# A change to a kernel

A Trainium2 kernel in raw Bass. Each change is traced through the code before it is run; then its result is given, and at the end why.

## The inputs

From the reference program:

~~~python
D_MODEL = 1024
BATCH = 1
SEQ = 256
DEPTH = 2
PLE_DIM = 256
FOX_HEADS = 8
FOX_HEAD_DIM = 64
FOX_WIDTH = FOX_HEADS * FOX_HEAD_DIM
Q_BLOCK = 128
POOL_WINDOWS = (2, 4, 8, 16)
POOL_GROUPS = 4
POOL_GROUP_DIM = 128
POOL_WIDTH = POOL_GROUPS * POOL_GROUP_DIM
GDN_HEADS = 4
GDN_HEAD_DIM = 128
GDN_WIDTH = GDN_HEADS * GDN_HEAD_DIM
GDN_CONV = 4
GDN_CHUNK = 64
N_BRANCHES = 3
IN_SPLITS = (3 * FOX_WIDTH, FOX_HEADS, POOL_WIDTH, 3 * GDN_WIDTH, GDN_HEADS, GDN_HEADS, GDN_WIDTH, N_BRANCHES * D_MODEL)
IN_WIDTH = sum(IN_SPLITS)
PEER_HEADS = 8
PEER_KEYS = 128
PEER_N_EXPERTS = PEER_KEYS * PEER_KEYS
PEER_QUERY_DIM = 256
PEER_HALF = PEER_QUERY_DIM // 2
PEER_TOPK = 16
PEER_TOKEN_BLOCK = 128
DEEPNORM_ALPHA = (2 * DEPTH) ** 0.25
DEEPNORM_BETA = (8 * DEPTH) ** -0.25
LN_EPS = 1e-5
RMS_EPS = 1e-6
L2_EPS = 1e-6
kernel_name = "hybrid_fox_pool_gdn_peer_deepnorm"
_drawn_inputs = setup_inputs
def setup_inputs(seed: int = 0) -> dict:
    key = jax.random.key(seed)
    ks = jax.random.split(key, 26)
    f32 = jnp.float32
    nrm = lambda k, shape, s: jax.random.normal(k, shape, f32) * s
    dt = jnp.exp(jax.random.uniform(ks[9], (DEPTH, GDN_HEADS), f32, math.log(1e-3), math.log(1e-1)))
    return {
        "x": nrm(ks[0], (BATCH, SEQ, D_MODEL), 1.0),
        "p": nrm(ks[1], (DEPTH, BATCH, SEQ, PLE_DIM), 1.0),
        "w_in": nrm(ks[2], (DEPTH, D_MODEL, IN_WIDTH), D_MODEL ** -0.5),
        "fox_fb": 3.0 + nrm(ks[3], (DEPTH, FOX_HEADS), 0.5),
        "pool_w": nrm(ks[4], (DEPTH, POOL_GROUPS, POOL_GROUP_DIM, POOL_GROUP_DIM), POOL_GROUP_DIM ** -0.5),
        "pool_scale": 1.0 + nrm(ks[5], (DEPTH, POOL_WIDTH), 0.1),
        "gdn_conv": nrm(ks[6], (DEPTH, GDN_CONV, 1, 3 * GDN_WIDTH), GDN_CONV ** -0.5),
        "gdn_a_log": jnp.log(jax.random.uniform(ks[7], (DEPTH, GDN_HEADS), f32, 1.0, 16.0)),
        "gdn_dt_bias": dt + jnp.log(-jnp.expm1(-dt)),
        "gdn_norm": 1.0 + nrm(ks[8], (DEPTH, GDN_HEAD_DIM), 0.05),
        "w_branch": nrm(ks[10], (DEPTH, N_BRANCHES, FOX_WIDTH, D_MODEL), FOX_WIDTH ** -0.5),
        "w_out": nrm(ks[11], (DEPTH, D_MODEL, D_MODEL), D_MODEL ** -0.5 * DEEPNORM_BETA),
        "ln1_g": 1.0 + nrm(ks[12], (DEPTH, D_MODEL), 0.05),
        "ln1_b": nrm(ks[13], (DEPTH, D_MODEL), 0.02),
        "peer_wq": nrm(ks[14], (DEPTH, D_MODEL, PEER_HEADS * PEER_QUERY_DIM), D_MODEL ** -0.5),
        "peer_k1": nrm(ks[15], (DEPTH, PEER_HEADS, PEER_KEYS, PEER_HALF), PEER_HALF ** -0.5),
        "peer_k2": nrm(ks[16], (DEPTH, PEER_HEADS, PEER_KEYS, PEER_HALF), PEER_HALF ** -0.5),
        "peer_u": nrm(ks[17], (DEPTH, PEER_N_EXPERTS, D_MODEL), D_MODEL ** -0.5),
        "peer_v": nrm(ks[18], (DEPTH, PEER_N_EXPERTS, D_MODEL), DEEPNORM_BETA),
        "ple_gate": nrm(ks[19], (DEPTH, D_MODEL, D_MODEL), D_MODEL ** -0.5),
        "ple_proj": nrm(ks[20], (DEPTH, PLE_DIM, D_MODEL), PLE_DIM ** -0.5 * DEEPNORM_BETA),
        "ln2_g": 1.0 + nrm(ks[21], (DEPTH, D_MODEL), 0.05),
        "ln2_b": nrm(ks[22], (DEPTH, D_MODEL), 0.02),
    }
def setup_inputs(seed=0):
    import zlib
    import numpy as np
    out = dict(_drawn_inputs(seed))
    spreads = {}
    factors = {}
    for name, (base, spread) in spreads.items():
        noise = np.random.default_rng([zlib.crc32(name.encode()), seed]).standard_normal(out[name].shape)
        drawn = base * np.exp(spread * noise) if base else spread * noise
        out[name] = __import__('jax').numpy.asarray(drawn.astype(out[name].dtype))
    for name, factor in factors.items():
        out[name] = (out[name] * factor).astype(out[name].dtype)
    return out
~~~

## The kernel

This version passes the check below. Parts that the changes do not touch are left out, as marked.

~~~python
import itertools
from contextlib import ExitStack
import numpy as np
import concourse.bass as bass
from concourse import mybir
F32 = mybir.dt.float32
F32R = mybir.dt.float32r
U32 = mybir.dt.uint32
ALU = mybir.AluOpType
ACT = mybir.ActivationFunctionType
AX_X = mybir.AxisListType.X
P = 128
D = 1024
KT = D // P
T = 256
NB = T // P
DEPTH = 2
# ... lines 18 to 24 left out
EH, KEYS, TOPK = 8, 128, 16
NE = KEYS * KEYS
# ... lines 27 to 32 left out
PIECE = 1024
RAWS, HIS = 7, 6
# ... lines 35 to 45 left out
Q_PW = Q_WS + KT * 16
Q_PT = Q_PW + 512
NPARAM = Q_PT + 2 * T
RING = 8
# ... lines 50 to 57 stand in the diff
    s += [("smallT",), ("pool", 0), ("pool", 1), ("small", 0), ("small", 1), ("softplus",)]
    s += [("gdn", 0, 0), ("gdn", 0, 1), ("cum", 0), ("cum", 1), ("cumT",)]
    s += [("gdn", 1, 0), ("gdn", 1, 1), ("gbc", 0), ("gbc", 1)]
# ... lines 61 to 75 left out
        chain.append([(k, lev, c) for k in (("ty", "uy") if lev < LEVELS - 1 else ("uy",)) for c in range(2)])
# ... lines 77 to 90 left out
        s += chain[i] if i < len(chain) else []
        s += fill[i] if i < len(fill) else []
    s += tail
# ... lines 94 to 117 stand in the diff
def group_list():
    g = []
    for kind in ("pool", "gdn0", "gdn1", "gdn2", "fq", "fk", "fv"):
        if kind in ("fq", "fk"):
            g.append(([(kind, 0), (kind, 1)], True, [None, (kind, 0), None, (kind, 1)]))
# ... lines 123 to 128 left out
    for kind, n in (("gate", 0), ("gate", 1), ("br", 0), ("br", 1), ("gate", 2), ("br", 2)):
        if kind == "gate":
            g += [([(kind, n, c, 0), (kind, n, c, 1)], True, [None, None, None, (kind, n, c, 1)]) for c in range(n == 0, 2)]
        else:
            g.append(([(kind, n, c, b) for c in range(2) for b in range(2)], True, [None, (kind, n, 0, 1), None, (kind, n, 1, 1)]))
    g += [([("out", c, 0), ("out", c, 1)], True, [None, None, None, ("out", c, 1)]) for c in range(2)]
# ... lines 135 to 155 stand in the diff
        late = st[len(st) // 2] if lo else st[0]
# ... lines 157 to 185 stand in the diff
            return ctx.enter_context(nc.sbuf_tensor(name, [P, cols], dt))
        def sem(name):
            return ctx.enter_context(nc.semaphore(name))
        cst = sb("cst", NCONST)
        par = sb("par", NPARAM)
        lnr = sb("lnr", 2 * D)
        h = sb("h", NB * D).rearrange("p (b d) -> p b d", b=NB)
        def two_ways(name, cols):
            with nc.sbuf_tensor(name + "_r", [P, cols], F32R) as rounded:
                pass
            return sb(name, cols), rounded
        hidden, hidden_r = two_ways("hidden", 2 * KT * T)
# ... lines 198 to 204 stand in the diff
        def at(off, n):
            return arena[:, off:off + n]
# ... lines 207 to 235 left out
        DT = at(5120, 512).rearrange("p (b n) -> p b n", b=2)
        osq = at(20492, 512)
# ... lines 238 to 244 stand in the diff
        scs = scs_flat.rearrange("p (b l n) -> p b l n", b=2, l=16)
        sl = at(14336, 256).rearrange("p (s n) -> p s n", s=2)
# ... lines 247 to 249 left out
        top, posf, idxf, texp = (at(14784 + 16 * i, 16) for i in range(4))
        eq = at(14848, TOPK * NCAND).rearrange("p (k c) -> p k c", k=TOPK)
        diag = at(17760, 512).rearrange("p (i n) -> p i n", i=4)
        emb_gate = at(18272, 2048).rearrange("p (b d) -> p b d", b=2)
# ... lines 254 to 282 left out
        after = cst[:, C_AFTER:C_AFTER + P]
# ... lines 284 to 296 left out
            return ap.unsqueeze(1).broadcast_to([ap.shape[0], n, ap.shape[1]])
        ident_in, consts_in, consts_back, out_sent = sem("ident_in"), sem("consts_in"), sem("consts_back"), sem("out_sent")
# ... lines 299 to 306 stand in the diff
        dve_step, act_step = sem("dve_step"), sem("act_step")
        sp_neg, sp_exp, sp_one, sp_ln, logs_ready = (sem(n) for n in ("sp_neg", "sp_exp", "sp_one", "sp_ln", "logs_ready"))
        ecum_ready, dt_ready, conv_ready, silu_ready = (sem(n) for n in ("ecum_ready", "dt_ready", "conv_ready", "silu_ready"))
        sq_ready, ss_ready, rs_ready = (sem(n) for n in ("sq_ready", "ss_ready", "rs_ready"))
        u_init, x1_ready, x_ready = (sem(n) for n in ("u_init", "x1_ready", "x_ready"))
        fmax_ready, fexp_ready = sem("fmax_ready"), sem("fexp_ready")
# ... lines 313 to 319 stand in the diff
        idx_staged, wts_staged = sem("idx_staged"), sem("wts_staged")
        dot_ready, dot_used, diag_ready, row_used = (sem(n) for n in ("dot_ready", "dot_used", "diag_ready", "row_used"))
        acc_filled, acc_drained, base_ready = sem("acc_filled"), sem("acc_drained"), sem("base_ready")
# ... lines 323 to 329 left out
        def filled(L, step):
            b, use = place(L, step)
            return bank_filled[b], use + 1
        def drained(L, step):
            b, use = place(L, step)
            return bank_drained[b], use + 1
        def dense_consts(L):
            return (consts_back, 16 * L) if L else (consts_in, 16)
# ... lines 338 to 345 stand in the diff
                return wide_filled, 2 * L + step[1] + 1
            if step is None:
# ... lines 348 to 360 stand in the diff
            return row_used, RING + (L + 1) * NB * RANKS - 4
        def first_group(L):
            return [(L, (0, j)) for j in range(len(GROUPS[0][2]))] if L < DEPTH else []
        HI_STEPS = [st for st in FILLS if st[0] in ("hT", "mT", "poolmix", "foT", "oT")]
# ... lines 365 to 376 left out
        @block.sync
        def _(sp):
# ... lines 379 to 390 stand in the diff
                sp.dma_start(raw[:, n % RAWS, 0:cols], weights[L * len(PIECES) + PIECES.index(piece)][:, 0:cols]).then_inc(piece_in[n % RAWS], 16)
            for b in range(NB):
                sp.wait_ge(h2_ready, (DEPTH - 1) * NB + b + 1)
                sp.dma_start(out[b * P:(b + 1) * P, :], h[:, b, :]).then_inc(out_sent, 16)
            sp.wait_ge(out_sent, 16 * NB)
        @block.gpsimd
        def _(pool):
            pool.dma_start(par[:, :], params[0]).then_inc(params_in, 16)
            pool.sem_inc(row_used, RING)
            for L in range(DEPTH):
                for step in STEPS:
                    kind = step[0]
                    if step == ("hT", 0, 0):
                        pool.wait_ge(small_hi_ready, L + 1)
                        nc.gpsimd.tensor_tensor(w_small[:, 1, :], par[:, Q_WS:Q_WS + KT * 16], w_small[:, 0, :].bitcast(F32), ALU.subtract).then_inc(small_lo_ready, 1)
# ... lines 406 to 410 left out
                    if step == ("gbc", 1):
                        pool.wait_ge(cum_out, 16 * (L + 1))
                        if L:
                            pool.wait_ge(h2_ready, NB * L)
                        every = cum_rows[L].unsqueeze(0)
                        pool.dma_start(cdiag, every[:, :, 0:P].broadcast_to([P, FH, P])).then_inc(cdiag_in, 16)
                        pool.dma_start(ckeys, every.broadcast_to([P, FH, T])).then_inc(ckeys_in, 16)
# ... lines 418 to 420 left out
                        nc.gpsimd.tensor_tensor(ckeys[:, :, P:T], ckeys[:, :, P:T], each(cmask, FH), ALU.add).then_inc(cmask_added, 1)
                    if kind == "y" and step[2] and step[1] < LEVELS - 1:
                        pool.wait_ge(*dense_consts(L))
                        for c in range(2):
# ... lines 425 to 445 stand in the diff
                    if kind == "row":
                        _, r, i = step
                        n = r * TOPK + i
# ... lines 449 to 457 stand in the diff
                    if kind == "experts":
                        b = step[1]
                        n0 = (L * NB + b) * RANKS
                        with pool.Fori(0, EH) as r:
                            for i in range(TOPK):
                                pool.wait_ge(row_used, r * TOPK + (n0 + i + 1))
                                pool.nop(nofuse=True)
                                if i % HALF == 0:
                                    pool.wait_ge(idx_ready, r * 2 + (2 * (L * NB + b) * EH + i // HALF + 1))
                                    pool.nop(nofuse=True)
                                if i % RING == 0:
                                    nc.gpsimd.tensor_copy(stage[:, i:i + RING], idxu[:, bass.ds(r * TOPK + (b * RANKS + i), RING)]).then_inc(idx_staged, 1)
                                    pool.wait_ge(idx_staged, r * 2 + (L * 2 * EH + i // RING + 1))
                                    pool.nop(nofuse=True)
                                nc.gpsimd.indirect_dma_start(
                                    slots[i % RING][:, :], None, experts[:, :],
                                    bass.IndirectOffsetOnAxis(stage[:, i:i + 1], 0)).then_inc(slot_in[i % RING], 16)
                    if kind == "ln2" and step[1] == 1 and L + 1 < DEPTH:
                        pool.wait_ge(*filled(L, ("pp", 1, 1)))
                        pool.wait_ge(*last_rows(L))
# ... lines 478 to 481 left out
        def _(pe):
            mm, tp = nc.tensor.matmul, nc.tensor.transpose
            pe.wait_ge(ident_in, 16)
            def split(L, g, j):
                n = split_number(L, (g, j))
                pe.wait_ge(*lo_ready(L, (g, j)))
# ... lines 488 to 494 stand in the diff
            def mm3(dst, left, right, start, stop):
                mm(dst, left[0], right[0], start=start, stop=False)
                mm(dst, left[0], right[1], start=False, stop=False)
                return mm(dst, left[1], right[0], start=False, stop=stop)
            def token_major(L, g, pieces, src, blocks, kt, uses):
                for j in pieces:
# ... lines 501 to 507 left out
                    if uses and j != pieces[-1]:
                        read(L, g, j, last)
            def first_query(L, ps, b):
                for i in range(2):
                    w = whole(L, GROUP_OF["wq0", b], i)
                    for k in range(KT):
# ... lines 514 to 522 stand in the diff
                read(L, g, i, last)
                return last
            def feature_half(L, g, ps, j, i):
                w = split(L, g, j)
                for k in range(KT):
                    last = mm3(ps[:, i * T:(i + 1) * T], [x[:, k * P:(k + 1) * P] for x in w], [hT[:, i2, k, :] for i2 in range(2)], k == 0, k == KT - 1)
                read(L, g, j, last)
                return last
            def feature_major(L, g, ps, p):
                feature_half(L, g, ps, 2 * p, 0)
                return feature_half(L, g, ps, 2 * p + 1, 1)
            def gate_piece(L, g, j, blocks):
                w = split(L, g, j)
                for ps, b in blocks:
                    for i in range(2):
# ... lines 538 to 543 stand in the diff
                    kind = step[0]
                    if kind == "row":
                        _, r, i = step
                        n = r * TOPK + i
                        if n == 0:
                            if L:
                                pe.wait_ge(h2_ready, L * NB)
# ... lines 551 to 561 left out
                    if kind == "experts":
# ... lines 563 to 568 left out
                        def weigh(r, i, ends):
# ... lines 570 to 573 left out
                            last.then_inc(acc_filled if ends else row_used, 1)
# ... lines 575 to 587 left out
                    if kind == "pgw":
                        _, c, j = step
                        blocks = []
                        for b in range(2):
                            bk, use = place(L, ("pg", c, b))
# ... lines 593 to 599 stand in the diff
                        continue
                    if kind == "wide":
                        _, i, j = step
# ... lines 603 to 605 left out
                        if j == 3:
                            ends[1].then_inc(wide_filled, 1)
# ... lines 608 to 615 left out
                    blocks = [(ps, step[-1])]
                    if both and step[-1]:
                        ends[1].then_inc(bank_filled[bk], 1)
# ... lines 619 to 628 left out
                    if kind in ("hT", "h1T"):
                        _, b, q = step
                        if kind == "h1T":
                            pe.wait_ge(h1_ready, L * NB + b + 1)
                        elif L:
                            pe.wait_ge(h2_ready, (L - 1) * NB + b + 1)
# ... lines 635 to 638 left out
                    elif kind == "smallT":
                        pe.wait_ge(small_lo_ready, L + 1)
                        for b in range(2):
                            for q in range(2):
                                pe.wait_ge(*drained(L, ("hT", b, q)))
# ... lines 644 to 651 left out
                    elif kind == "wq0":
                        for q in range(2):
                            pe.wait_ge(*drained(L, ("h1T", step[1], q)))
# ... lines 655 to 792 left out
                    elif kind == "fo":
                        _, b, hp = step
                        pe.wait_ge(*drained(L, ("pt", b, hp)))
# ... lines 796 to 816 left out
                    elif kind == "out":
                        _, c, b = step
                        for b2 in range(2) if both else (b,):
                            for q in range(2):
                                pe.wait_ge(*drained(L, ("mT", b2, q)))
                        token_major(L, g, range(4), hT, blocks, KT, both or b == 1)
                        last = ends[b]
# ... lines 824 to 830 stand in the diff
                        _, c, b = step
                        pT = par[:, Q_PT:Q_PT + 2 * T].rearrange("p (k t) -> p k t", k=2)
                        w = whole(L, g, c)
                        for k in range(2):
                            last = mm(ps, pT[:, k, b * P:(b + 1) * P], w[:, k * 512:(k + 1) * 512], start=k == 0, stop=k == 1)
# ... lines 836 to 839 left out
        def _(act):
            AC = nc.scalar.activation
            links = [0]
            def link(ins, r=None):
                links[0] += 1
                ins.then_inc(act_step, 1)
                act.wait_ge(act_step, links[0] if r is None else r * ROW_LINKS + links[0])
# ... lines 847 to 853 left out
            def split_hi(L, piece):
                n = split_number(L, piece)
                act.wait_ge(*loaded(L, piece))
# ... lines 857 to 862 stand in the diff
                for step in STEPS:
                    kind = step[0]
                    for piece in split_at(L, step):
                        split_hi(*piece)
                    if step == ("hT", 0, 0):
                        act.wait_ge(params_in, 16 * (L + 1))
                        AC(w_small[:, 0, :], par[:, Q_WS:Q_WS + KT * 16], ACT.Copy).then_inc(small_hi_ready, 1)
# ... lines 870 to 877 left out
                    if kind == "wide_out":
                        act.wait_ge(wide_filled, 2 * L + step[1] + 1)
                        for b in range(NB):
                            AC((first_gate if step[1] else zs)[:, b, :], acc[:, b * 512:(b + 1) * 512], ACT.Copy).then_inc(wide_drained, 1)
                        continue
                    if kind == "late":
                        act.wait_ge(wide_drained, NB * (2 * L + 2))
                        AC(zs, zs, ACT.Silu).then_inc(late_ready, 1)
# ... lines 886 to 899 stand in the diff
                    if kind == "softplus":
                        act.wait_ge(sp_neg, L + 1)
# ... lines 902 to 919 left out
                    if kind == "texp":
                        act.wait_ge(top_ready, L * 2 * EH + step[1] + 1)
                        AC(texp, texp, ACT.Exp).then_inc(texp_ready, 1)
                        continue
                    if kind == "row":
# ... lines 925 to 933 left out
                        act.wait_ge(row_used, n0 + n + RING - 3)
                        AC(diag[:, i % 4, :], ident, ACT.Copy, scale=gw[:, i:i + 1]).then_inc(diag_ready, 1)
                        if i in ((6, 13) if r == 0 else (12,)):
                            act.wait_ge(top_ready, g0 + (r + AHEAD if i > 6 else 1) + 1)
                            AC(texp, texp, ACT.Exp).then_inc(texp_ready, 1)
                        continue
                    if kind == "experts":
# ... lines 941 to 943 left out
                        def head(r, beside, looped=True):
                            act.wait_ge(wts_ready, r + (g0 + 1))
                            act.nop(nofuse=True)
                            AC(wst[:, :], wts[:, bass.ds(r * TOPK + b * RANKS, TOPK)], ACT.Copy).then_inc(wts_staged, 1)
                            act.wait_ge(wts_staged, r + (L * EH + 1))
                            act.nop(nofuse=True)
                            for i in range(TOPK):
# ... lines 951 to 956 left out
                                act.wait_ge(row_used, r * TOPK + (n0 + i + RING - 3))
                                act.nop(nofuse=True)
                                AC(diag[:, i % 4, :], ident, ACT.Copy, scale=gw[:, i:i + 1]).then_inc(diag_ready, 1)
                                if i == 12 and beside == "select":
                                    act.wait_ge(top_ready, r + (g0 + AHEAD + 1))
                                    act.nop(nofuse=True)
                                    AC(texp, texp, ACT.Exp).then_inc(texp_ready, 1)
# ... lines 964 to 990 left out
                    if kind == "tr":
                        _, k3, b = step
                        if k3 < 2:
                            n = L * 4 + b * 2 + k3 + 1
                            act.wait_ge(*filled(L, step))
# ... lines 996 to 1094 left out
        def _(dve):
            TT, TS, STT, CP = nc.vector.tensor_tensor, nc.vector.tensor_scalar, nc.vector.scalar_tensor_tensor, nc.vector.tensor_copy
            links = [0]
            def link(ins, r=None):
                links[0] += 1
                ins.then_inc(dve_step, 1)
                dve.wait_ge(dve_step, links[0] if r is None else r * SELECT_LINKS + links[0])
                if r is not None:
                    dve.nop(nofuse=True)
            def numbers(L, g, half, r):
                ks = slice(half * HALF, (half + 1) * HALF)
# ... lines 1106 to 1111 left out
                TS(idxu[:, bass.ds(g * TOPK + half * HALF, HALF)], idxf[:, ks], float(L * NE), None, ALU.add).then_inc(idx_ready, 1)
            def select_head(L, g, r=None):
# ... lines 1114 to 1151 left out
                TS(texp, top, top[:, 0:1], None, ALU.subtract).then_inc(top_ready, 1)
# ... lines 1153 to 1160 left out
                TS(wts[:, bass.ds(g * TOPK, TOPK)], texp, trec[:, 0:1], None, ALU.mult).then_inc(wts_ready, 1)
# ... lines 1162 to 1168 left out
            def norm(src, r, b, n, ready):
# ... lines 1170 to 1172 left out
                STT(h[:, b, :], r, rstd[:, 0:1], lnr[:, D:2 * D], ALU.mult, ALU.add).then_inc(ready, 1)
# ... lines 1174 to 1177 left out
            def split_lo(L, piece):
                n, s = split_number(L, piece), raw_slot(L, piece)
                dve.wait_ge(w_hi_ready, n + 1)
                TT(w_lo[:, s, :], raw[:, s, :], w_hi[:, n % HIS, :].bitcast(F32), ALU.subtract).then_inc(w_lo_ready, 1)
            dve.sem_inc(diag_ready, 1)
            for L in range(DEPTH):
# ... lines 1184 to 1191 stand in the diff
                    if step == ("ln2", 1):
                        for piece in first_group(L + 1)[0:1]:
                            split_lo(*piece)
                    if kind == "softplus":
# ... lines 1196 to 1227 left out
                    if kind == "stats":
                        b = step[1]
                        if b == 0:
                            dve.wait_ge(ln_in, 16 * (2 * L + 1))
# ... lines 1232 to 1240 left out
                    if kind == "ln2":
                        b = step[1]
                        dve.wait_ge(ln_in, 16 * (2 * L + 2))
# ... lines 1244 to 1254 left out
                    if kind == "select":
                        dve.wait_ge(*drained(L, ("sc", 0, step[1])))
# ... lines 1257 to 1261 left out
                    if kind == "row":
# ... lines 1263 to 1270 left out
                        if r == 0 and i in (1, 7):
                            dve.wait_ge(*drained(L, ("sc", 0, 1 if i == 1 else AHEAD)))
                        if r and i == 0:
                            if r + AHEAD < EH:
                                dve.wait_ge(*drained(L, ("sc", 0, r + AHEAD)))
                            elif r + AHEAD == EH:
                                for hd in range(EH):
                                    dve.wait_ge(*drained(L, ("sc", 1, hd)))
# ... lines 1279 to 1284 left out
                    if kind == "experts":
                        b = step[1]
                        n0 = (L * NB + b) * RANKS
                        def head(r, beside, looped):
# ... lines 1289 to 1293 left out
                            for i in range(TOPK):
                                dve.wait_ge(dot_used, r * TOPK + (n0 + i + 1))
                                dve.wait_ge(slot_in[i % RING], r * 32 + (n0 // RING + i // RING + 1) * 16)
# ... lines 1297 to 1360 left out
                    elif kind == "tr":
                        _, k3, b = step
                        if k3 < 2:
                            n = L * 4 + b * 2 + k3 + 1
                            cols = slice(4 * k3, 4 * k3 + 4)
# ... lines 1366 to 1434 left out
                    elif kind == "fo":
# ... lines 1436 to 1438 left out
                        if b and hp == 0:
                            dve.wait_ge(*filled(L, ("foT", 0)))
                        dve.wait_ge(*filled(L, step))
                        TT(fo[:, hp * P:(hp + 1) * P].rearrange("p (j d) -> p j d", j=2), ps[:, 0:P].rearrange("p (j d) -> p j d", j=2), over(frs[:, b, 2 * hp:2 * hp + 2], FD), ALU.mult).then_inc(done, 1)
                    elif kind == "br":
# ... lines 1444 to 1446 left out
                        dve.wait_ge(*filled(L, step))
# ... lines 1448 to 1458 left out
                    elif kind == "out":
                        _, c, b = step
                        cs = slice(c * 512, (c + 1) * 512)
                        dve.wait_ge(*filled(L, step))
                        STT(rr[:, b, cs], h[:, b, cs], ALPHA, ps, ALU.mult, ALU.add).then_inc(done, 1)
                    elif kind == "pg":
# ... lines 1465 to 1467 left out
                        dve.wait_ge(*drained(L, ("pp", c, b)))
# ... lines 1469 to 1490 left out
        for kind, (rb, tb) in enumerate(((0, 0), (0, 1), (1, 1))):
# ... lines 1492 to 1501 left out
def kernel(x, p, w_in, fox_fb, pool_w, pool_scale, gdn_conv, gdn_a_log, gdn_dt_bias, gdn_norm, w_branch, w_out,
# ... lines 1503 to 1518 left out
    pieces = np.zeros((DEPTH * len(PIECES), P, PIECE), np.float32)
    params = np.zeros((DEPTH, P, NPARAM), np.float32)
    lnrows = np.empty((DEPTH, 2, P, 2 * D), np.float32)
    for L in range(DEPTH):
        def put(step, w, by_tile=False):
# ... lines 1524 to 1528 left out
        for step, start in zip((("pool", 0), ("gdn", 0, 0), ("gdn", 1, 0), ("gdn", 2, 0), ("wide", 0, 0), ("fq", 0), ("fk", 0), ("fv", 0)), columns):
# ... lines 1530 to 1534 left out
        for c in range(2):
            put(("out", c, 0), w_out[L][:, c * BW:(c + 1) * BW])
            put(("pg", c, 0), ple_gate[L][:, c * BW:(c + 1) * BW])
        put(("pp", 0, 0), np.concatenate([ple_proj[L][:, :BW], ple_proj[L][:, BW:]]))
        for hd in range(EH):
# ... lines 1540 to 1547 stand in the diff
        q[:, Q_NORM] = gdn_norm[L]
        q[:, Q_BIAS:Q_BIAS + 8] = fox_fb[L]
        q[:, Q_BIAS + 8:Q_BIAS + 12] = gdn_dt_bias[L]
# ... lines 1551 to 1555 left out
        lnrows[L, 0] = np.concatenate([ln1_g[L], ln1_b[L]])
        lnrows[L, 1] = np.concatenate([ln2_g[L], ln2_b[L]])
    experts = np.concatenate([peer_u.reshape(DEPTH * NE, D), peer_v.reshape(DEPTH * NE, D)], 1)
# ... lines 1559 to 1567 left out
~~~

## The check

Each version is built for the chip and then run in the instruction-level simulator with its race detector on. The run must end, and the outputs must be finite and agree with the reference within bounds. A version can fail by a data race, a semaphore race, a deadlock, NaN or inf, wrong values, a read of memory that it has not written, or a refusal by the build. The simulator fills memory that was never written with NaN and refuses most reads of bytes that still belong to an earlier tile.

## Change 1, to the kernel above

~~~diff
--- before.py
+++ after.py
@@ -50,8 +50,8 @@
 RANKS = EH * TOPK
 AHEAD = 2
 SELECT_LINKS = 24
-RAW_HEADS = 3
 HALF = TOPK // 2
+RING_HEADS = 3
 ROW_LINKS = TOPK
 def steps():
     s = [("hT", b, q) for b in range(2) for q in range(2)]
@@ -94,24 +94,24 @@
     s += sum(br(2), [])
     s += [("mT", b, q) for b in range(2) for q in range(2)]
     s += [("out", 0, 0), ("out", 0, 1), ("out", 1, 0), ("stats", 0), ("ln1", 0), ("out", 1, 1)]
-    s += [("h1T", 0, 0), ("h1T", 0, 1), ("h1hi", 0), ("stats", 1), ("ln1", 1), ("wq0", 0), ("sc", 0, 0)]
-    s += [("h1T", 1, 0), ("h1T", 1, 1), ("select", 0), ("h1hi", 1), ("wq0", 1), ("sc", 1, 0), ("texp", 0)]
+    s += [("h1T", 0, 0), ("h1T", 0, 1), ("stats", 1), ("ln1", 1), ("wq0", 0), ("sc", 0, 0)]
+    s += [("h1T", 1, 0), ("h1T", 1, 1), ("select", 0), ("wq0", 1), ("sc", 1, 0), ("texp", 0)]
     s += [("wqh", 0, 1), ("wq", 0, 1), ("sc", 0, 1), ("sc", 1, 1)]
     s += [("wqh", 1, 0), ("wq", 1, 0), ("sc", 0, 2), ("sc", 1, 2)]
     beside = {(0, 9): [("wqh", 1, 1)], (0, 12): [("wq", 1, 1)], (0, 14): [("sc", 0, 3), ("sc", 1, 3)]}
     beside |= {(hd - 3, 3): [("wqh", hd // 2, hd % 2)] for hd in range(4, EH)}
     beside |= {(hd - 3, 6): [("wq", hd // 2, hd % 2)] for hd in range(4, EH)}
     beside |= {(hd - 3, 9): [("sc", 0, hd), ("sc", 1, hd)] for hd in range(4, EH)}
-    beside |= {(5, 1): [("pp", 0, 0), ("pp", 1, 0)], (5, 4): [("pp", 0, 1), ("pp", 1, 1)]}
-    beside |= {at: [("pgw", 0, j)] for j, at in enumerate(((5, 7), (5, 10), (5, 13), (6, 0)))}
-    beside |= {at: [("pgw", 1, j)] for j, at in enumerate(((6, 4), (6, 7), (6, 10), (6, 13)))}
-    beside |= {(6 + c, 2 - c): [("pg", c, 0), ("pg", c, 1)] for c in range(2)}
+    beside |= {(4, 12): [("pp", 0, 0), ("pp", 1, 0)], (5, 2): [("pp", 0, 1), ("pp", 1, 1)]}
+    beside |= {at: [("pgw", 0, j)] for j, at in enumerate(((5, 5), (5, 9), (5, 13), (6, 1)))}
+    beside |= {at: [("pgw", 1, j)] for j, at in enumerate(((6, 5), (6, 9), (6, 13), (7, 1)))}
+    beside |= {(6 + c, 2): [("pg", c, 0), ("pg", c, 1)] for c in range(2)}
     for r in range(EH):
         for i in range(TOPK):
             s += [("row", r, i)] + beside.get((r, i), [])
     s += [("ln2", 0), ("experts", 1), ("ln2", 1)]
     return s
-NO_BANK = {"wide", "wide_out", "late", "softplus", "onorm", "stats", "ln1", "ln2", "select", "texp", "h1hi", "wqh", "pgw", "row", "experts"}
+NO_BANK = {"wide", "wide_out", "late", "softplus", "onorm", "stats", "ln1", "ln2", "select", "texp", "wqh", "pgw", "row", "experts"}
 STEPS = steps()
 FILLS = [s for s in STEPS if s[0] not in NO_BANK]
 NBANK = 6
@@ -135,21 +135,25 @@
     for hd in range(EH):
         if hd:
             made = ("wq", hd // 2, hd % 2)
-            g.append(([made], hd >= RAW_HEADS, [None, made]))
+            g.append(([made], False, [None if hd < RING_HEADS else made, made]))
         else:
             g.append(([("wq0", 0), ("wq0", 1)], False, [("wq0", 1), ("wq0", 1)]))
-        g.append(([("sc", 0, hd), ("sc", 1, hd)], False, [("sc", 1, hd)]))
+            g.append(([("sc", 0, 0), ("sc", 1, 0)], False, [("sc", 1, 0)]))
+            g.append(([("sc", b, hd) for hd in range(1, EH) for b in range(NB)], False, [("sc", 1, 4), ("sc", 1, EH - 1)]))
     g.append(([("pp", c, b) for b in range(2) for c in range(2)], False, [("pp", 0, 1), ("pp", 1, 1)]))
     for c in range(2):
-        g.append(([("pg", c, 0), ("pg", c, 1)], True, [None, None, None, ("pg", c, 1)]))
+        g.append(([("pg", c, 0), ("pg", c, 1)], False, [None, None, None, ("pg", c, 1)]))
     return g
 GROUPS = group_list()
 GROUP_OF = {step: i for i, g in enumerate(GROUPS) for step in g[0]}
 PIECES = [(i, j) for i, g in enumerate(GROUPS) for j in range(len(g[2]))]
 SPLIT_PIECES = [(i, j) for i, j in PIECES if GROUPS[i][1]]
-COUNTED = [(i, j) for i, j in PIECES if GROUPS[i][2][j] is None]
+EXTRAS = [(GROUP_OF["wq", hd // 2, hd % 2], j) for hd in range(RING_HEADS, EH) for j in range(2)]
+EXTRAS += [(GROUP_OF["sc", 0, 1], j) for j in range(2)]
+RING_PIECES = [piece for piece in PIECES if piece not in EXTRAS]
+COUNTED = [(i, j) for i, j in RING_PIECES if GROUPS[i][2][j] is None]
 def dense_splits(lo):
-    order = [i for i, g in enumerate(GROUPS) if g[1] and g[0][0][0] not in ("wq", "pg")]
+    order = [i for i, g in enumerate(GROUPS) if g[1]]
     at = {}
     for a, b in zip(order, order[1:]):
         st = GROUPS[a][0]
@@ -157,29 +161,8 @@
         for j, step in enumerate(st if st[0][0] == "wide" else (st[0], st[0], late, late)):
             at.setdefault(step, []).append((b, j))
     return at
-def put_splits(at, step, places):
-    for j, at_step in enumerate(places):
-        at.setdefault(at_step, []).append((GROUP_OF[step], j))
-def splits():
-    at = dense_splits(False)
-    put_splits(at, ("wq", 1, 1), [("row", 0, i) for i in (4, 6)])
-    for hd in range(4, EH):
-        put_splits(at, ("wq", hd // 2, hd % 2), [("row", hd - 3, i) for i in (0, 2)])
-    put_splits(at, ("pg", 0, 0), [("row", 5, i) for i in (4, 7, 10, 13)])
-    put_splits(at, ("pg", 1, 0), [("row", 6, i) for i in (1, 4, 7, 10)])
-    return at
-def lo_splits():
-    at = dense_splits(True)
-    put_splits(at, ("wq", 1, 1), [("row", 0, i) for i in (8, 10)])
-    for hd in range(4, EH):
-        put_splits(at, ("wq", hd // 2, hd % 2), [("row", hd - 3, i) for i in (1, 3)])
-    put_splits(at, ("pg", 0, 0), [("row", 5, i) for i in (5, 8, 11, 14)])
-    put_splits(at, ("pg", 1, 0), [("row", 6, i) for i in (2, 5, 8, 11)])
-    return at
-SPLIT_AT = splits()
-LO_SPLIT_AT = lo_splits()
-POOL_LO = [(GROUP_OF["wq", 1, 1], j) for j in range(2)]
-DVE_LO = [piece for piece in SPLIT_PIECES if piece not in POOL_LO]
+SPLIT_AT = dense_splits(False)
+LO_SPLIT_AT = dense_splits(True)
 def build(nc, x, weights, params, lnrows, consts, experts, cum_rows, out):
     with ExitStack() as ctx:
         def sb(name, cols, dt=F32):
@@ -198,7 +181,9 @@
         raw_all, lo_all = two_ways("raw", RAWS * PIECE)
         raw = raw_all.rearrange("p (s n) -> p s n", s=RAWS)
         w_lo = lo_all.rearrange("p (s n) -> p s n", s=RAWS)
-        w_hi = sb("w_hi", HIS * PIECE, F32R).rearrange("p (s n) -> p s n", s=HIS)
+        hi_all, hi_rounded = two_ways("w_hi", HIS * PIECE)
+        w_hi = hi_rounded.rearrange("p (s n) -> p s n", s=HIS)
+        h1w = hidden[:, 0:KT * T].rearrange("p (k t) -> p k t", k=KT)
         hT = hidden_r.rearrange("p (i k t) -> p i k t", i=2, k=KT)
         w_small = sb("w_small", 2 * KT * 16, F32R).rearrange("p (i n) -> p i n", i=2)
         arena, arena_r = two_ways("arena", 25612)
@@ -238,7 +223,6 @@
         rr = at(1024, 2048).rearrange("p (b d) -> p b d", b=2)
         slots = [at(2 * D * i, 2 * D) for i in range(4)] + [at(21516 + 2 * D * i, 2 * D) for i in range(2)]
         slots += [at(15648, 2 * D), cst[:, C_DMASK:C_DMASK + 2 * D]]
-        h1w = slots[7].rearrange("p (k t) -> p k t", k=KT)
         qpT = at(20320, 1024).rearrange("p (k t) -> p k t", k=4)
         base = at(8192, 2048).rearrange("p (b d) -> p b d", b=2)
         scs_flat = at(10240, 4096)
@@ -299,8 +283,9 @@
         x_in = [sem(f"x_in{b}") for b in range(NB)]
         params_in, ln_in = sem("params_in"), sem("ln_in")
         piece_in = [sem(f"piece_in{i}") for i in range(RAWS)]
+        extra_in = [sem(f"extra_in{i}") for i in range(len(EXTRAS))]
         piece_used, w_hi_ready = sem("piece_used"), sem("w_hi_ready")
-        w_lo_ready, pool_lo_ready = sem("w_lo_ready"), sem("pool_lo_ready")
+        w_lo_ready = sem("w_lo_ready")
         act_hi_ready, small_hi_ready, small_lo_ready = (sem(n) for n in ("act_hi_ready", "small_hi_ready", "small_lo_ready"))
         bank_filled = [sem(f"bank_filled{i}") for i in range(NBANK)]
         bank_drained = [sem(f"bank_drained{i}") for i in range(NBANK)]
@@ -313,7 +298,7 @@
         cum_out, ckeys_in, cdiag_in, cmask_added = (sem(n) for n in ("cum_out", "ckeys_in", "cdiag_in", "cmask_added"))
         oss_ready, ors_ready, on_ready = (sem(n) for n in ("oss_ready", "ors_ready", "on_ready"))
         merged_ready, var_ready, rstd_ready = (sem(n) for n in ("merged_ready", "var_ready", "rstd_ready"))
-        h1_ready, h2_ready, h1_hi_ready, h1_lo_ready = (sem(n) for n in ("h1_ready", "h2_ready", "h1_hi_ready", "h1_lo_ready"))
+        h1_ready, h2_ready = sem("h1_ready"), sem("h2_ready")
         top_ready, texp_ready, idx_ready, wts_ready = (sem(n) for n in ("top_ready", "texp_ready", "idx_ready", "wts_ready"))
         slot_in = [sem(f"slot_in{i}") for i in range(RING)]
         wide_filled, wide_drained, late_ready = (sem(n) for n in ("wide_filled", "wide_drained", "late_ready"))
@@ -338,8 +323,26 @@
         def landed(L, n):
             return slot_in[n % RING], 16 * (L * NB * RANKS // RING + n // RING + 1)
         def loaded(L, piece):
-            n = L * len(PIECES) + PIECES.index(piece)
+            if piece in EXTRAS:
+                return extra_in[EXTRAS.index(piece)], 16 * (L + 1)
+            n = L * len(RING_PIECES) + RING_PIECES.index(piece)
             return piece_in[n % RAWS], 16 * (n // RAWS + 1)
+        def extra_home(L, piece):
+            e = EXTRAS.index(piece)
+            if e < HIS:
+                return hi_all[:, hi_slot(L, e) * PIECE:][:, 0:PIECE]
+            if e < HIS + 2:
+                return emb_gate[:, e - HIS, :]
+            if e < HIS + 4:
+                return base[:, e - HIS - 2, :]
+            return hidden[:, KT * T + (e - HIS - 4) * PIECE:][:, 0:PIECE]
+        def extra_free(L, piece):
+            e = EXTRAS.index(piece)
+            if e < HIS:
+                return used(L, SPLIT_PIECES[e - HIS])
+            return filled(L, ("mT", 1, 1) if e < HIS + 4 else ("out", 1, 1))
+        def hi_slot(L, e):
+            return (split_number(L, SPLIT_PIECES[e - HIS])) % HIS
         def used(L, piece):
             step = GROUPS[piece[0]][2][piece[1]]
             if step and step[0] == "wide":
@@ -348,13 +351,11 @@
                 return piece_used, L * len(COUNTED) + COUNTED.index(piece) + 1
             return filled(L, step)
         def raw_slot(L, piece):
-            return (L * len(PIECES) + PIECES.index(piece)) % RAWS
+            return (L * len(RING_PIECES) + RING_PIECES.index(piece)) % RAWS
         def split_number(L, piece):
             return L * len(SPLIT_PIECES) + SPLIT_PIECES.index(piece)
         def lo_ready(L, piece):
-            if piece in POOL_LO:
-                return pool_lo_ready, L * len(POOL_LO) + POOL_LO.index(piece) + 1
-            return w_lo_ready, L * len(DVE_LO) + DVE_LO.index(piece) + 1
+            return w_lo_ready, split_number(L, piece) + 1
         def split_at(L, step):
             return [(L, piece) for piece in SPLIT_AT.get(step, ())]
         def last_rows(L):
@@ -379,12 +380,19 @@
             sp.dma_start(cst[:, C_ID:C_ID + P], consts[:, C_ID:C_ID + P]).then_inc(ident_in, 16)
             for b in range(NB):
                 sp.dma_start(h[:, b, :], x[b * P:(b + 1) * P, :]).then_inc(x_in[b], 16)
-            stream = [(L, piece) for L in range(DEPTH) for piece in PIECES]
-            for n, (L, piece) in enumerate(stream):
+            o = RING_PIECES.index((GROUP_OF["out", 1, 0], 3))
+            ahead = {o: EXTRAS[HIS:HIS + 4], o + 3: EXTRAS[0:1], o + 4: EXTRAS[1:2], RING_PIECES.index((GROUP_OF["pp", 0, 0], 0)): EXTRAS[HIS + 4:] + EXTRAS[2:HIS]}
+            stream = [(L, i, piece) for L in range(DEPTH) for i, piece in enumerate(RING_PIECES)]
+            for n, (L, i, piece) in enumerate(stream):
+                if L and i == 0:
+                    sp.wait_ge(*last_rows(L - 1))
+                for extra in ahead.get(i, ()):
+                    sp.wait_ge(*extra_free(L, extra))
+                    cols = 3 * 2 * P if extra == EXTRAS[-1] else PIECE
+                    sp.dma_start(extra_home(L, extra)[:, 0:cols], weights[L * len(PIECES) + PIECES.index(extra)][:, 0:cols]).then_inc(extra_in[EXTRAS.index(extra)], 16)
                 if n >= RAWS:
-                    sp.wait_ge(*used(*stream[n - RAWS]))
-                if L and piece == PIECES[0]:
-                    sp.wait_ge(*last_rows(L - 1))
+                    old, _, last = stream[n - RAWS]
+                    sp.wait_ge(*used(old, last))
                 if n == 4:
                     sp.dma_start(cst[:, C_ID + P:], consts[:, C_ID + P:]).then_inc(consts_in, 16)
                 cols = 2 * P if GROUPS[piece[0]][0][0][0] == "sc" else PIECE
@@ -425,21 +433,6 @@
                             pool.wait_ge(*filled(L, ("y", step[1], c)))
                         for b in range(2):
                             nc.gpsimd.tensor_tensor(heads(Xm[:, b, :]), heads(lt[:, b, :]), each(lev(step[1] + 1), GH), ALU.mult).then_inc(x_ready, 1)
-                    if kind == "h1hi":
-                        b = step[1]
-                        tok = slice(b * P, (b + 1) * P)
-                        for q in range(2):
-                            ks = slice(4 * q, 4 * q + 4)
-                            pool.wait_ge(h1_hi_ready, 2 * (L * NB + b) + q + 1)
-                            nc.gpsimd.tensor_tensor(hT[:, 1, ks, tok], h1w[:, ks, tok], hT[:, 0, ks, tok].bitcast(F32), ALU.subtract).then_inc(h1_lo_ready, 1)
-                    for piece in LO_SPLIT_AT.get(step, ()):
-                        if piece in POOL_LO:
-                            n, rs = split_number(L, piece), raw_slot(L, piece)
-                            pool.wait_ge(w_hi_ready, n + 1)
-                            nc.gpsimd.tensor_tensor(w_lo[:, rs, :], raw[:, rs, :], w_hi[:, n % HIS, :].bitcast(F32), ALU.subtract).then_inc(pool_lo_ready, 1)
-                    if step == ("mT", 0, 0):
-                        pool.wait_ge(*filled(L, ("pt", 1, 3)))
-                        pool.dma_start(lnr[:, :], lnrows[L, 0]).then_inc(ln_in, 16)
                     if step == ("select", 0):
                         pool.wait_ge(h1_ready, NB * (L + 1))
                         pool.dma_start(lnr[:, :], lnrows[L, 1]).then_inc(ln_in, 16)
@@ -449,9 +442,6 @@
                         if i % HALF == 0:
                             pool.wait_ge(idx_ready, 2 * (L * NB * EH + r) + i // HALF + 1)
                         pool.wait_ge(row_used, L * NB * RANKS + n + 1)
-                        if n == RING - 1:
-                            pool.wait_ge(*filled(L, ("wq", 1, 0)))
-                            pool.wait_ge(h1_lo_ready, 4 * (L + 1))
                         nc.gpsimd.indirect_dma_start(
                             slots[n % RING][:, :], None, experts[:, :],
                             bass.IndirectOffsetOnAxis(idxu[:, n:n + 1], 0)).then_inc(slot_in[n % RING], 16)
@@ -488,7 +478,7 @@
                 return w_hi[:, n % HIS, :], w_lo[:, raw_slot(L, (g, j)), :]
             def whole(L, g, j):
                 pe.wait_ge(*loaded(L, (g, j)))
-                return raw[:, raw_slot(L, (g, j)), :]
+                return extra_home(L, (g, j)) if (g, j) in EXTRAS else raw[:, raw_slot(L, (g, j)), :]
             def read(L, g, j, last):
                 if GROUPS[g][2][j] is None:
                     last.then_inc(piece_used, 1)
@@ -514,9 +504,6 @@
                         last = mm(ps[:, i * P:(i + 1) * P], w[:, k * P:(k + 1) * P], h1w[:, k, b * P:(b + 1) * P], start=k == 0, stop=k == KT - 1)
                 return last
             def query_half(L, g, ps, i):
-                if GROUPS[g][1]:
-                    pe.wait_ge(h1_lo_ready, 4 * (L + 1))
-                    return feature_half(L, g, ps, i, i)
                 w = whole(L, g, i)
                 for k in range(KT):
                     last = mm(ps[:, i * T:(i + 1) * T], w[:, k * P:(k + 1) * P], h1w[:, k, :], start=k == 0, stop=k == KT - 1)
@@ -538,6 +525,13 @@
                         k = 2 * j + i
                         ends[b] = mm3(ps, [hT[:, i2, k, b * P:(b + 1) * P] for i2 in range(2)], [x[:, i * 512:(i + 1) * 512] for x in w], k == 0, k == KT - 1)
                 read(L, g, j, ends[1])
+            def embedding_piece(L, g, j, blocks):
+                w = whole(L, g, j)
+                for ps, b in blocks:
+                    for i in range(2):
+                        k = 2 * j + i
+                        ends[b] = mm(ps, h1w[:, k, b * P:(b + 1) * P], w[:, i * 512:(i + 1) * 512], start=k == 0, stop=k == KT - 1)
+                read(L, g, j, ends[1])
             ends = [None, None]
             for L in range(DEPTH):
                 for step in STEPS:
@@ -593,7 +587,7 @@
                             if j == 0:
                                 pe.wait_ge(bank_drained[bk], use)
                             blocks.append((psum[:, bk, :], b))
-                        gate_piece(L, GROUP_OF["pg", c, 0], j, blocks)
+                        embedding_piece(L, GROUP_OF["pg", c, 0], j, blocks)
                         if j == 3:
                             for b in range(2):
                                 ends[b].then_inc(bank_filled[place(L, ("pg", c, b))[0]], 1)
@@ -824,7 +818,8 @@
                     elif kind == "sc":
                         _, b, hd = step
                         pe.wait_ge(*drained(L, ("wq", hd // 2, hd % 2) if hd else ("wq0", b)))
-                        w = whole(L, g, 0)
+                        at_hd = 0 if hd == 0 else hd - 1
+                        w = whole(L, g, at_hd // 4)[:, at_hd % 4 * 2 * P:][:, 0:2 * P]
                         for j in range(2):
                             last = mm(ps[:, j * P:(j + 1) * P], qpT[:, 2 * (hd % 2) + j, b * P:(b + 1) * P], w[:, j * P:(j + 1) * P], start=True, stop=True)
                     elif kind == "pp":
@@ -857,6 +852,9 @@
                 if n >= HIS:
                     m = n - HIS
                     act.wait_ge(*used(m // len(SPLIT_PIECES), SPLIT_PIECES[m % len(SPLIT_PIECES)]))
+                    e = m % len(SPLIT_PIECES) - len(SPLIT_PIECES) + HIS
+                    if e >= 0:
+                        act.wait_ge(*filled(m // len(SPLIT_PIECES), GROUPS[EXTRAS[e][0]][0][0]))
                 AC(w_hi[:, n % HIS, :], raw[:, raw_slot(L, piece), :], ACT.Copy).then_inc(w_hi_ready, 1)
             act.sem_inc(dot_used, TOPK)
             for L in range(DEPTH):
@@ -886,14 +884,6 @@
                         AC(first_gate, first_gate, ACT.Sigmoid).then_inc(late_ready, 1)
                         continue
                     if kind in ("select", "stats", "wqh", "pgw"):
-                        continue
-                    if kind == "h1hi":
-                        b = step[1]
-                        tok = slice(b * P, (b + 1) * P)
-                        for q in range(2):
-                            ks = slice(4 * q, 4 * q + 4)
-                            act.wait_ge(*drained(L, ("h1T", b, q)))
-                            AC(hT[:, 0, ks, tok], h1w[:, ks, tok], ACT.Copy).then_inc(h1_hi_ready, 1)
                         continue
                     if step in (("softplus",), ("tr", 0, 0), ("mT", 0, 0), ("ln2", 1)) or kind == "onorm":
                         roots()
@@ -1184,8 +1174,7 @@
                 for step in STEPS:
                     kind = step[0]
                     for piece in LO_SPLIT_AT.get(step, ()):
-                        if piece in DVE_LO:
-                            split_lo(L, piece)
+                        split_lo(L, piece)
                     if step == ("smallT",):
                         for piece in first_group(L)[1 if L else 0:]:
                             split_lo(*piece)
@@ -1540,8 +1529,10 @@
             put(("wq", hd // 2, hd % 2) if hd else ("wq0", 0), peer_wq[L][:, hd * 2 * P:(hd + 1) * 2 * P], True)
         keys = np.stack([peer_k1[L], peer_k2[L]], 1)
         keys = keys.transpose(3, 0, 1, 2).reshape(P, 2 * PIECE)
-        for hd in range(EH):
-            pieces[L * len(PIECES) + PIECES.index((GROUP_OF["sc", 0, hd], 0)), :, 0:2 * P] = keys[:, hd * 2 * P:(hd + 1) * 2 * P]
+        n = L * len(PIECES) + PIECES.index((GROUP_OF["sc", 0, 0], 0))
+        pieces[n, :, 0:2 * P] = keys[:, 0:2 * P]
+        pieces[n + 1] = keys[:, 2 * P:2 * P + PIECE]
+        pieces[n + 2, :, 0:6 * P] = keys[:, 2 * P + PIECE:]
         q = params[L]
         q[:, Q_CONV:Q_CONV + 48] = gdn_conv[L][:, 0, :].reshape(CONV, 12, P).transpose(2, 1, 0).reshape(P, 48)
         q[:, Q_PSC:Q_PSC + 4] = pool_scale[L].reshape(4, P).T
~~~

### Trace

1. The diff, hunk by hunk.
- Constants: `RAW_HEADS` goes, `RING_HEADS = 3` comes.
- Step list: `h1hi` removed; `pp`, `pgw`, `pg` moved inside the rows.
- Groups: `wq` and `pg` become unsplit; the `sc` keys become one small group plus a two-piece group.
- `EXTRAS`, `RING_PIECES`, `COUNTED`: some pieces leave the raw ring.
- The split helpers are removed; the dense tables remain.
- Buffers: `w_hi` gets a plain view `hi_all`; `h1w` moves from `slots[7]` to the first half of `hidden`.
- Semaphores: `extra_in` added; `pool_lo_ready`, `h1_hi_ready`, `h1_lo_ready` dropped.
- Helpers: `loaded`, `extra_home`, `extra_free`, `hi_slot`, `raw_slot`, `lo_ready`.
- Sync stream: extras loaded by `ahead`, the layer wait moved earlier.
- Pool: the `h1hi` block, the low-split block and the `("mT", 0, 0)` block removed; the `n == RING - 1` waits removed.
- PE: `whole`, `query_half`, `embedding_piece`, `sc` indexing.
- ACT: an extra wait in `split_hi`; `h1hi` removed. DVE: `split_lo` unconditional.
- Host: key packing.

2. Do the group tables still index correctly? Both `sc` appends sit in the `else` branch, so they run only at `hd == 0`. The `wq0` group is followed by a one-piece group and a two-piece group. `EXTRAS` takes 2 pieces for each of heads 3 to 7, which is 10, plus 2 key pieces: 12. The host writes `pieces[n]`, `pieces[n + 1]` and `pieces[n + 2]`, which matches those consecutive groups. Keys are 2048 columns: 256 + 1024 + 768 = 2048, and the last load uses `3 * 2 * P` = 768. PE reads head 1 at piece 0 offset 0, head 4 at piece 0 offset 768, head 7 at piece 1 offset 512, ending at 768. The indexing holds.

3. Where do the extras live, and who frees each place? e = 0..5 go to `hi_all` slots, e = 6, 7 to `emb_gate`, 8, 9 to `base`, 10, 11 to the second half of `hidden`. The split pieces now end with the two `out` groups, 8 pieces; `SPLIT_PIECES[e - HIS]` names the last six. The load of e waits for `used` of that piece. In layer 1, `split_hi` waits for the old split piece and then for the `wq` step that read the extra, through `GROUPS[EXTRAS[e][0]][0][0]`. For `hidden`, `filled(L, ("out", 1, 1))` is after the last read of the low half by `out`. Other tenants of the arena ranges behind `emb_gate` and `base` are in left-out lines, so those two places stay unproved.

4. Is `h1w` in `hidden` overwritten while `out` still reads `hT`? PE issues `("out", 1, 1)` before `("h1T", 0, 0)`, and the Trainium skill's TensorE page states that matmuls complete in program order. A drain that waits for the `h1T` fill therefore comes after those reads. The step order closes this.

5. Does SP stall on its own extras? At ring index o it waits for `filled(L, ("mT", 1, 1))` before it loads piece 3 of the second `out` group. The dense table splits that group at `out` steps of the first, after `mT`, so `mT` does not need piece o. At o + 3 and o + 4 the waits are on `out` pieces already streamed. At the `pp` position the waits are on `out` again. No circle inside this stream.

6. Removed blocks now, with the waits that go with them. The semaphores `h1_hi_ready`, `h1_lo_ready` and `pool_lo_ready` lose both setters and waiters: `query_half` drops its wait, the Pool waits at `n == RING - 1` are gone, and `lo_ready` names only `w_lo_ready`. Those pair off.

The third Pool block removed is

`if step == ("mT", 0, 0):`
`pool.wait_ge(*filled(L, ("pt", 1, 3)))`
`pool.dma_start(lnr[:, :], lnrows[L, 0]).then_inc(ln_in, 16)`

This has nothing to do with the low split. Is the load re-issued elsewhere in the diff? The sync hunk adds only `extra_home` loads; no other hunk mentions `lnr`. The hunk header goes from 21 lines to 6, and 7 + 5 + 3 removed lines make exactly 15, so it was not left as context.

7. Who still waits on `ln_in`? DVE, at `stats` with b == 0: `dve.wait_ge(ln_in, 16 * (2 * L + 1))`, and at `ln2`: `dve.wait_ge(ln_in, 16 * (2 * L + 2))`. Neither is altered. These counts ask for two increments of 16 per layer. The passing version prints exactly two: the removed one and `("select", 0)`. Could a left-out line hold another increment? A third per layer would not fit the 2L + 1 and 2L + 2 counts, and left-out lines are unchanged by the diff.

8. Values by hand for L = 0. `ln_in` starts at 0. DVE reaches `("stats", 0)` and waits for 16. The only remaining setter is the Pool block at `("select", 0)`, which begins `pool.wait_ge(h1_ready, NB * (L + 1))`, that is `h1_ready >= 2`. `h1_ready` rises through `norm(..., ready)` on DVE, at `ln1` for each b; both `ln1` steps come after `("stats", 0)` in DVE's queue. So DVE waits for Pool's DMA, and Pool waits for DVE's norms. Neither can move: `ln_in` stays 0, `h1_ready` stays 0.

9. What follows from the stall? PE stops at `h1T`, which needs `pe.wait_ge(h1_ready, L * NB + b + 1)`. ACT stops later on banks or `top_ready`. SP ends waiting for pieces never read. No output is stored. This stop does not depend on any schedule, since each engine's queue is in order.

10. Remaining places briefly. `embedding_piece` multiplies fp32 `h1w` by fp32 `w`, 512 columns into one bank, within the 512 limit. The `beside` keys do not collide: (4, 9), (4, 12), (5, 2) and so on up to (7, 2). The `pgw` pieces of column c all precede their `pg` step. Pool's gather into `slots[7]` no longer needs the `wq` wait, because `h1w` has left that slot. None of these runs before the stop.

11. Weighing. The missing load of `lnrows[L, 0]` gives a certain circular wait in layer 0. A possible race of the early loads into `emb_gate` or `base` with unseen tenants is only a possibility, and wrong values from stale norm rows cannot arise because the wait is never met. The forecast is a deadlock: DVE at `("stats", 0)` on `ln_in`, Pool at `("select", 0)` on `h1_ready`.

Verdict before the run: it deadlocks (chance of passing: 3 in 100).

### Result

The version deadlocked.

~~~text
DeadlockException: Deadlock detected!
simulate(): machine quiescent with 25 timeline(s) still parked — deadlock:
  core 0 I-12887: parked on SemWait { wait: SyncWait { sync_type: semaphore, id: 107, ant_name: Some("ln_in"), wait_mode: sem_ge_imm, wait_value: Some(16), wait_reg: None }, receive_overhead_ns: 11 }
  core 0 I-240: parked on SemWait { wait: SyncWait { sync_type: semaphore, id: 134, ant_name: Some("bank_filled1"), wait_mode: sem_ge_imm, wait_value: Some(28), wait_reg: None }, receive_overhead_ns: 0 }
  core 0 I-4064: parked on SemWait { wait: SyncWait { sync_type: semaphore, id: 174, ant_name: Some("h1_ready"), wait_mode: sem_ge_imm, wait_value: Some(1), wait_reg: None }, receive_overhead_ns: 29 }
  core 0 I-512: parked on SemWait { wait: SyncWait { sync_type: semaphore, id: 174, ant_name: Some("h1_ready"), wait_mode: sem_ge_imm, wait_value: Some(2), wait_reg: None }, receive_overhead_ns: 8 }
  core 0 I-8529: parked on SemWait { wait: SyncWait { sync_type: semaphore, id: 172, ant_name: Some("var_ready"), wait_mode: sem_ge_imm, wait_value: Some(1), wait_reg: None }, receive_overhead_ns: 8 }
[cut]
~~~

## Trying a fix

Steps 6 to 8 found it: `ln_in` at 16 is DVE's wait at `("stats", 0)`, `h1_ready` at 2 is Pool's at `("select", 0)`, and `h1_ready` at 1 is PE's. The message is cut. Restoring the removed `lnrows[L, 0]` load on Pool supplies the first 16.

~~~diff
--- before.py
+++ after.py
@@ -434,4 +434,7 @@
                         for b in range(2):
                             nc.gpsimd.tensor_tensor(heads(Xm[:, b, :]), heads(lt[:, b, :]), each(lev(step[1] + 1), GH), ALU.mult).then_inc(x_ready, 1)
+                    if step == ("mT", 0, 0):
+                        pool.wait_ge(*filled(L, ("pt", 1, 3)))
+                        pool.dma_start(lnr[:, :], lnrows[L, 0]).then_inc(ln_in, 16)
                     if step == ("select", 0):
                         pool.wait_ge(h1_ready, NB * (L + 1))
~~~

Each layer again adds 32 to `ln_in`, which matches the counts `2 * L + 1` and `2 * L + 2`, and the first load needs nothing from the norms. The restored lines use no new memory. The remaining risk is a second fault that the stop hid, such as the early extras in `emb_gate` and `base`, or `h1w` in `hidden`; the printed waits appear to cover them, so a pass is the likelier end. Chance of passing: 82 in 100.

The patched version passed the check.

The run confirms that restoring the `lnrows[L, 0]` load ends the deadlock; the patched version was not run on a chip. The patch cures the fault, since it brings back both data and increment. It gives up only the deletion of these three lines, and no other printed place needs mending. The early extras passed within the whole version, with no run testing them alone. "The printed waits appear to cover them" rests partly on left-out lines.

## Why change 1 failed

A counted wait can be met only if enough increments reach it that do not themselves depend on that wait. Before the change, the load at `("mT", 0, 0)` met DVE's wait at `("stats", 0)`, because its block waits only for the fill of `("pt", 1, 3)` and for no `h1_ready` count of the same layer. A chip would hang too; the Trainium skill's page on debugging hangs lists unsatisfiable semaphore waits as a cause. The chip was not run.

The trace in hindsight. The forecast before the run was right. Steps 6 to 8 decided it, and they hold: the third removed Pool block, the unchanged waits, and the circle, with 7 + 5 + 3 = 15 removed lines.

Step 9 is likely false in "ACT stops later on banks or `top_ready`": `I-8529` is parked on `var_ready` for 1, and is likely ACT. The message does not name the engine, and the lines that use `var_ready` are left out.

Step 3 left `emb_gate` and `base` open, on left-out lines. The patched version has the same early loads; its pass settles that doubt in the simulator, not on a chip.

To carry over. When a change removes a `then_inc`, match it to the waits still standing on that semaphore. Then check that the remaining increments still reach each count, and that none of those needed for a count depends on work that comes after the wait.
